# A change to a kernel

A Trainium2 kernel in raw Bass. Each change is traced through the code before it is run; then its result is given, and at the end why.

## The inputs

From the reference program:

~~~python
D_MODEL = 1024
BATCH = 1
SEQ = 256
DEPTH = 1
HEAD_DIM = 64
ROT_DIM = HEAD_DIM // 4
ROPE_THETA = 500000.0
NORM_EPS = 1e-6
NEG_INF = -1e30
BIG = 1e30
A_HEADS = 8
A_BLOCK = 256
A_TOPK = 3
A_QBLOCK = 64
B_HEADS = 8
B_KV_HEADS = 2
B_GROUP = B_HEADS // B_KV_HEADS
CMP_LEN = 32
CMP_STRIDE = 16
CMP_HIDDEN = 256
SLC_BLOCK = 64
SLC_TOPN = 16
WINDOW = 512
B_QBLOCK = 64
PEER_HEADS = 8
PEER_NKEYS = 128
PEER_N = PEER_NKEYS * PEER_NKEYS
PEER_QDIM = 256
PEER_HALF = PEER_QDIM // 2
PEER_TOPK = 16
PEER_CHUNK = 128
A_WIDTH = A_HEADS * HEAD_DIM
B_WIDTH = B_HEADS * HEAD_DIM
B_KV_WIDTH = B_KV_HEADS * HEAD_DIM
N_BRANCH = 2
IN_COLS = 3 * A_WIDTH + B_WIDTH + 6 * B_KV_WIDTH + 3 * B_HEADS + N_BRANCH * D_MODEL
DEPTH_2 = 2
N_MIXERS = 2
N_ATTN_LAYERS = (DEPTH_2 + 1) // 2
N_POOL_LAYERS = DEPTH_2 // 2
GRID_W = 64
EPS = 1e-6
N_HEADS = D_MODEL // HEAD_DIM
N_KV_HEADS = 4
GQA_GROUP = N_HEADS // N_KV_HEADS
Q_BLOCK = 128
ROPE_THETA_2 = 10000.0
ROPE_PAIRS = HEAD_DIM // 4
def setup_inputs(seed=0):
    out = dict(first_inputs(seed))
    for name, value in second_inputs(seed + 1).items():
        if name != "x":
            out[name + "_2"] = value
    return out
def setup_inputs(seed=0):
    import zlib
    import numpy as np
    out = dict(_drawn_inputs(seed))
    spreads = {}
    factors = {'b_merge': 2.994,
     'a_q_g': 4.592,
     'a_k_g': 3.921,
     'b_q_g': 3.898,
     'b_kc_g': 6.066,
     'b_ks_g': 5.519,
     'b_kw_g': 5.397,
     'cmp_pos_k': 4.72,
     'cmp_k_b1': 8.0,
     'cmp_k_b2': 8.0,
     'cmp_v_b1': 5.614,
     'cmp_v_b2': 3.386,
     'attn_norm_2': 4.946,
     'attn_q_gain_2': 8.0,
     'attn_k_gain_2': 7.574,
     'xattn_norm_2': 7.773,
     'mem_norm_2': 5.405,
     'ffn_conv_b_2': 3.004}
    for name, (base, spread) in spreads.items():
        noise = np.random.default_rng([zlib.crc32(name.encode()), seed]).standard_normal(out[name].shape)
        drawn = base * np.exp(spread * noise) if base else spread * noise
        out[name] = __import__('jax').numpy.asarray(drawn.astype(out[name].dtype))
    for name, factor in factors.items():
        out[name] = (out[name] * factor).astype(out[name].dtype)
    return out
~~~

## The kernel

This version passes the check below. Parts that the changes do not touch are left out, as marked.

~~~python
from contextlib import ExitStack
import numpy as np
import concourse.bass as bass
from concourse import mybir
F32 = mybir.dt.float32
F32R = mybir.dt.float32r
U32 = mybir.dt.uint32
BF16 = mybir.dt.bfloat16
ALU = mybir.AluOpType
ACT = mybir.ActivationFunctionType
AXX = mybir.AxisListType.X
P = 128
S = 256
T = S // P
D = 1024
KD = D // P
HD = 64
NEG = -1e30
LOW = -3.0e38
EPS = 1e-6
A_HEADS = B_HEADS = 8
KV_HEADS = 2
N_NORMED = 28
NORMED = N_NORMED * HD
AV, VS, VW, KC, VC, BG = NORMED, NORMED + 512, NORMED + 640, NORMED + 768, NORMED + 896, NORMED + 1024
PROJ = BG + 3 * B_HEADS
N_WIN = -(-PROJ // 512)
CMP_LEN, CMP_STRIDE, CMP_HID = 32, 16, 256
N_CMP = (S - CMP_LEN) // CMP_STRIDE + 1
PEER_HEADS, NKEYS, TOPK = 8, 128, 16
DEPTH2 = 2
N_HEADS, N_KV = 16, 4
QKV = (N_HEADS + 2 * N_KV) * HD
X_HEADS, X_HD = 4, 256
D_FF = 2816
NF = D_FF // P
POOL_WINDOWS = (2, 4, 8, 16)
GRID_W = 64
UNIT_COLS = 1024
RAW = 8
NSPLIT = 4
BEGIN = 2
SCALED = 2
POOL_TOKEN = 3
CAND_ROWS = ((0, 1, TOPK), (1, 3, 8), (4, 4, 4), (8, 8, 1))
N_CAND = sum(n * width for _, n, width in CAND_ROWS)
def weight_units():
    out = [("win", n, q) for n in range(N_WIN) for q in range(4)] + [("mg", c) for c in range(8)]
    out += [("cmp", kv, q) for kv in range(2) for q in range(4)] + [("mg", c) for c in range(8, 16)]
    out += [("up", f) for f in range(KD)] + [("out", k) for k in range(KD)] + [("wq", c) for c in range(16)]
    out += [("xk", 0, c) for c in range(KD)] + [("xv", 0, k) for k in range(KD)]
    out += [("xk", 1, c) for c in range(KD)]
    out += [("qkv", n, q) for n in range(3) for q in range(4)]
    out += [("xv", 1, k) for k in range(KD)]
    for i in range(DEPTH2):
        out += [("wo", k) for k in range(KD)] if i == 0 else [("pool", g) for g in range(2)]
        out += [("xq", i, c) for c in range(KD)] + [("xo", i, k) for k in range(KD)]
        out += [("ffu", i, c) for c in range(2 * NF)] + [("ffd", i, k) for k in range(NF)]
    return out
UNITS = weight_units()
UNIT = {name: n for n, name in enumerate(UNITS)}
CHOICE = UNIT[("wq", 0)]
# ... lines 63 to 69 stand in the diff
    out += [(("mg", g), "a") for g in range(4)]
    out += [(("hid", kv), "d") for kv in range(2)] + [(("mg", 4), "a")]
    out += [(("hidT", kv), "d") for kv in range(2)] + [(("mg", 5), "a")]
    out += [(("c2", kv), "d") for kv in range(2)] + [(("mg", 6), "a")]
    out += [(("kcT",), "d"), (("mg", 7), "a")]
    out += [(("qkt", m), "a") for m in range(7)]
    out += [(("scmp", g), "d") for g in range(KV_HEADS)] + [(("ya", p), "d") for p in range(4)]
    out += [(("pct", m), "a") for m in range(4)] + [(("yb", r), "d") for r in range(4)]
    out += [(("up", f), "d") for f in range(KD)]
    for hp in range(4):
        out += [(("pq", g), "a") for g in (2 * hp, 2 * hp + 1)] + [(("sc", m), "a") for m in (2 * hp, 2 * hp + 1)]
    out += [(("xk", 0, g), "a") for g in range(4)] + [(("ua", e), "a") for e in range(BEFORE)]
    out += [(("et", m), "a") for m in range(3)] + [(("ua", e), "a") for e in range(BEFORE, EARLY)]
    out += [(("xk", 1, g), "a") for g in range(4)]
    out += [(("qkv", n, t), "da"[t]) for n in range(3) for t in range(T)]
    for i in range(DEPTH2):
        if i == 0:
            out += [(("qkt2", m), "a") for m in range(5)] + [(("y2", p), "d") for p in range(8)]
        else:
            out += [(("pm", g), "d") for g in range(4)] + [(("py", t, g), "d") for t in range(T) for g in range(2)]
        out += [(("xq", i, g), "a") for g in range(4)] + [(("yx", i, h), "d") for h in range(X_HEADS)]
        out += [(("ffu", i, f), "d") for f in range(NF)]
    return out
GROUPS = bank_groups()
GROUP = {name: q for q, (name, _) in enumerate(GROUPS)}
RING = 4
def freed(q):
    who = GROUPS[q][1]
    return who, sum(1 for _, w in GROUPS[:q + 1] if w == who)
NORMS = ["norm1", "mem", "norm2", "attn", "x0", "ffn0", "pool", "x1", "ffn1", "final"]
TURNS = ["norm1", "norm2", "mem0", "mem1", "attn", "x0", "ffn0", "x1", "ffn1"]
GAINS_OF = TURNS + ["pool"]
WIDE = ["out", "xv0", "peer", "xv1", "wo", "xo0", "ffd0", "xo1", "ffd1"]
JOBS = {"ab": 0, "self": 24, "x0": 40, "x1": 44}
class Columns:
    def __init__(self, at=0):
        self.at = at
    def take(self, n):
        self.at += n
        return slice(self.at - n, self.at)
SM = Columns()
IDENT, EPSC, GAINS, IOTA = SM.take(P), SM.take(1), SM.take(len(GAINS_OF) * KD), SM.take(NKEYS)
SMALL1 = IOTA.start
CONV, BMERGE, PKEYS = SM.take(DEPTH2 * 2 * NF * 4), SM.take(2 * KD), SM.take(2 * NKEYS)
# ... lines 114 to 118 left out
def block_stack(nc: bass.Bass, x, mem, weights, expert_u, expert_v, small, layer1, band, wide_gains, out):
    with ExitStack() as ctx:
        def sb(name, shape, dt=F32):
            return ctx.enter_context(nc.sbuf_tensor(name, shape, dt))
        def sem(name):
            return ctx.enter_context(nc.semaphore(name))
# ... lines 125 to 129 left out
        early_a = early.enter_context(nc.sbuf_tensor("early_a", [P, EARLY, S], F32))
        early_u = early.enter_context(nc.sbuf_tensor("early_u", [P, 2, UNIT_COLS], F32))
# ... lines 132 to 139 left out
        raw0 = sb("raw0", [P, 4, UNIT_COLS])
# ... lines 141 to 149 left out
        def tensor(scope, name, *dims, dt=F32):
            return scope.enter_context(nc.sbuf_tensor(name, [P, *dims], dt))
# ... lines 152 to 201 left out
        layer.close()
        mask = consts1[:, MASK].rearrange("p (t n) -> p t n", t=T)
        cmask = consts1[:, CMASK].rearrange("p (t n) -> p t n", t=T)
        cany = consts1[:, CANY]
        cpos = consts1[:, CPOS].rearrange("p (v k) -> p v k", v=2)
        cb1 = consts1[:, CB1].rearrange("p (v n) -> p v n", v=2)
        cb2 = consts1[:, CB2].rearrange("p (v n) -> p v n", v=2)
        cw2 = consts1[:, CW2].rearrange("p (v k n) -> p v k n", v=2, k=2)
        kcg = consts1[:, KCG]
        choice = ExitStack()
        Hp = tensor(choice, "Hp", T, D)
        memN = tensor(choice, "memN", T, D)
        memT = tensor(choice, "memT", 2, KD, S, dt=F32R)
        kout = tensor(choice, "kout", KD, S)
        pick = tensor(choice, "pick", 16 * S + T * PEER_HEADS * 2 * NKEYS + 6500)
        c = Columns()
        pq = area(pick, c, 16, S)
        sc = area(pick, c, T, PEER_HEADS, 2, NKEYS)
        srep = area(pick, c, 2, NKEYS)
        v16 = area(pick, c, T, PEER_HEADS, 2, TOPK)
        i16 = area(pick, c, T, PEER_HEADS, 2, TOPK, dt=U32)
        cand = area(pick, c, T, PEER_HEADS, N_CAND)
        crep = area(pick, c, 2, N_CAND)
        tv = area(pick, c, T, PEER_HEADS, TOPK)
        ti = area(pick, c, T, PEER_HEADS, TOPK, dt=U32)
        tab = area(pick, c, 2, T * PEER_HEADS * TOPK, dt=U32)
        ptab = area(pick, c, 4 * T * PEER_HEADS * TOPK // 2, dt=BF16).rearrange("p (a t k h) -> p a t k h", a=4, t=T, k=TOPK)
        at16 = area(pick, c, T * PEER_HEADS * TOPK, dt=BF16).rearrange("p (s n) -> p s n", s=2)
        i16b = area(pick, c, TOPK * T * PEER_HEADS, dt=BF16).rearrange("p (j s t h) -> p j s t h", j=TOPK, s=2, t=T)
        onehot16 = pq[:, :, :].rearrange("p a t -> p (a t)").bitcast(BF16).rearrange("p (j n) -> p j n", j=TOPK)
        ex = area(pick, c, 2, T, TOPK * PEER_HEADS)
        tvk = area(pick, c, T, TOPK, PEER_HEADS)
        gsum = area(pick, c, 2, T, PEER_HEADS)
        hT32 = tensor(choice, "hT32", KD, S)
        memT_flat = f32(memT[:, :, :, :]).rearrange("p a k s -> p a (k s)")
        choice.close()
        first.close()
        run = ExitStack()
        gates = tensor(run, "gates", NKEYS, S)
        run.close()
        eT = raw0[:, 1, 0:3 * S].rearrange("p (k t) -> p k t", k=3)
        hots = raw0[:, 2:4, :].rearrange("p b (w j n) -> p b w j n", w=2, j=4)
        ones = act_e[:, :, :].rearrange("p b (j n) -> p b j n", j=SCALED)
# ... lines 245 to 257 stand in the diff
        H2 = tensor(second, "H2", T, D)
        kv_in = tensor(second, "kv_in", 2, 2048)
        kxT = kv_in[:, 0, :].rearrange("p (k s) -> p k s", k=KD)
        vx = kv_in[:, 1, :].rearrange("p (t d) -> p t d", t=T)
        wideg = tensor(second, "wideg", 2, D)
        bandm = tensor(second, "bandm", 8, S)
        ptmp = tensor(second, "ptmp", 2, 512)
        inner = ExitStack()
        oT = tensor(inner, "oT", 2, KD, S, dt=F32R)
        memT2_flat = f32(oT[:, :, :, :]).rearrange("p a k s -> p (a k s)")
        kout2 = bandm
        qkv = tensor(inner, "qkv", T, QKV)
        qkv_flat = qkv[:, :, :].rearrange("p t n -> p (t n)")
        qxT = qkv_flat[:, 0:KD * S].rearrange("p (k t) -> p k t", k=KD)
        qkT2 = tensor(inner, "qkT2", 12, S)
        rtmp2 = tensor(inner, "rtmp2", T, 4, 8, 2, 16)
        probs2 = tensor(inner, "probs2", 2560)
        c = Columns()
        Pr2, PT2 = area(probs2, c, 3, T, S), area(probs2, c, 2, T, S)
        sq2 = probs2[:, 0:2 * T * 512].rearrange("p (b t n) -> p b t n", b=2, t=T)
        hstat2 = tensor(inner, "hstat2", 3, T, 20)
        inner.close()
        inner = ExitStack()
        ff = tensor(inner, "ff", 2, NF, S, dt=F32R)
        cv = tensor(inner, "cv", 2, 2, S)
        inner.close()
        def head_block(n, end, src, sq, st):
            width = min(512, end - 512 * n)
            heads = slice(8 * n, 8 * n + width // HD)
            return src[:, :, 512 * n:512 * n + width], sq[:, n % 2, :, 0:width], [st[:, w, :, heads] for w in range(3)]
        def head_block1(n):
            return head_block(n, NORMED, projq, sq1, hstat1)
        def head_block2(n):
            return head_block(n, (N_HEADS + N_KV) * HD, qkv, sq2, hstat2)
        park = nc.dram_tensor("parked", (7, P, 2048), F32).ap()
        def sb_raw(u):
            slot = u % RAW
            if u < FIRST2:
                return raw0[:, slot, :] if slot < 4 else raw1a[:, slot - 4, :]
            return raw1b[:, slot, :] if slot < 4 else raw0[:, slot - 4, :]
        in_x, in_x2 = [sem(f"in_x{t}") for t in range(T)], sem("in_x_again")
        in_small, in_more, in_layer1 = sem("in_small"), sem("in_more"), sem("in_layer1")
        in_mem, in_band, in_wide, in_kv = sem("in_mem"), sem("in_band"), sem("in_wide"), sem("in_kv")
        w_landed = [sem(f"w_landed{s}") for s in range(RAW)]
        w_hi, w_freed = sem("w_hi_made"), sem("w_freed")
        w_lo_even, w_lo_odd, w_lo_choice = sem("w_lo_by_vector"), sem("w_lo_by_pool"), sem("w_lo_even_by_pool")
        u_landed = [sem(f"u_landed{s}") for s in range(2)]
        v_landed = [sem(f"v_landed{s}") for s in range(2)]
# ... lines 306 to 312 stand in the diff
        bank_freed = {"a": sem("bank_freed_by_scalar"), "d": sem("bank_freed_by_vector")}
        norm_sq, norm_root, norm_h, norm_t = sem("norm_sq"), sem("norm_root"), sem("norm_h"), sem("norm_t")
        norm_a, norm_d = sem("norm_hi_by_scalar"), sem("norm_lo_by_vector")
        wide_done, wide_out = sem("wide_done"), sem("wide_out")
        head_sq, head_sum, head_root, head_done = sem("head_sq"), sem("head_sum"), sem("head_root"), sem("head_done")
        pads = sem("key_pads_zeroed")
        gate3_done, blocks_done, merged_done = sem("gate3_done"), sem("blocks_done"), sem("merged_done")
        cmp_gelu, cmp_sum, cmp_root = sem("cmp_gelu"), sem("cmp_sum"), sem("cmp_root")
        cmp_key, cmp_less, cmp_exp, cmp_prob = sem("cmp_key"), sem("cmp_less"), sem("cmp_exp"), sem("cmp_prob")
        s_full, s_max, s_exp, s_prob = sem("scores_full"), sem("scores_max"), sem("scores_exp"), sem("scores_prob")
        t_full, t_out, y_full = sem("probsT_full"), sem("probsT_out"), sem("y_full")
        gate_less, gate_exp, ex_done = sem("gate_less"), sem("gate_exp"), sem("experts_done")
        hot_by_d, hot_by_p, hot_by_a = sem("hot_by_vector"), sem("hot_by_pool"), sem("hot_by_scalar")
        ones_made = sem("ones_made")
        hot_full, hot_out = sem("hot_full"), sem("hot_out")
        a_full, a_gelu, a_mul, a_hi = sem("a_full"), sem("a_gelu"), sem("a_times_gates"), sem("a_hi_made")
        a_w, a_v = sem("a_weighted"), sem("a_times_v")
        conv_a, conv_d, conv_s, conv_m = sem("conv_mid"), sem("conv_sum"), sem("conv_silu"), sem("conv_mul")
        pool_hi, pool_lo = sem("pool_hi"), sem("pool_lo")
        pool_done, final_h = sem("pool_done"), sem("final_h")
        chain = sem("vector_chain")
        stored = [sem(f"stored{n}") for n in range(2 * T)]
        def bank(name):
            return PS[4 + GROUP[name] % RING]
        def wait_full(eng, name):
            eng.wait_ge(bank_full, sum(1 for n, _ in GROUPS[:GROUP[name] + 1] if n[0] not in ("ya", "yb", "y2", "yx")))
        def wait_freed(eng, name):
            who, count = freed(GROUP[name])
            eng.wait_ge(bank_freed[who], count)
        def wait_wide(eng, name):
            eng.wait_ge(wide_out, 4 * (WIDE.index(name) + 1))
        def wait_wide_done(eng, name, t):
            eng.wait_ge(wide_done, T * WIDE.index(name) + t + 1)
        def lo_made(u):
            if u % 2:
                return w_lo_odd, u // 2 + 1
            if CHOICE <= u < FIRST2:
                return w_lo_choice, (u - CHOICE) // 2 + 1
            return w_lo_even, u // 2 + 1 - (0 if u < CHOICE else (FIRST2 - CHOICE) // 2)
        def wait_expert_slot(eng, u):
            if u - FIRST2 < 2:
                eng.wait_ge(a_full, NKEYS - 1 - EARLY + u - FIRST2)
            elif u - FIRST2 == 2:
# ... lines 356 to 361 stand in the diff
        def units_to(name):
            kind, at = name[0], name[1:]
            last = {
                "win": lambda: ("win", at[0], 3), "qkv": lambda: ("qkv", at[0], 3), "mg": lambda: ("mg", 2 * at[0] + 1),
                "hid": lambda: ("cmp", at[0], 3), "up": lambda: ("up", at[0]), "pq": lambda: ("wq", 2 * at[0] + 1),
                "xk": lambda: ("xk", at[0], 2 * at[1] + 1), "xq": lambda: ("xq", at[0], 2 * at[1] + 1),
                "ffu": lambda: ("ffu", at[0], 2 * at[1] + 1), "py": lambda: ("pool", 0),
                "out": lambda: ("out", KD - 1), "wo": lambda: ("wo", KD - 1), "xv": lambda: ("xv", at[0], KD - 1),
                "xo": lambda: ("xo", at[0], KD - 1), "ffd": lambda: ("ffd", at[0], NF - 1)}
            return UNIT[last[kind]()] + 1 if kind in last else 0
        def units_of_turn(name):
            first = {"norm1": ("win", 0, 0), "norm2": ("wq", 0), "attn": ("xk", 1, 6), "x": ("xq",), "ffn": ("ffu",)}
            key = first.get(name) or first.get(name[:-1])
            return UNIT[key if name in first else key + (int(name[-1]), 0)] + 3 if key else 0
        def split_word(name):
            return (name[:-1], int(name[-1])) if name[-1].isdigit() else (name,)
        def tok(t):
            return slice(t * P, (t + 1) * P)
        def heads_v(at, h):
            return slice(at - NORMED + h * HD, at - NORMED + (h + 1) * HD)
        def a_jobs():
            for h in range(A_HEADS):
                yield dict(
                    q=lambda t, h=h: [qkT[:, h // 2, tok(t)]], k=[qkT[:, 8 + h, :]], gate=None,
                    v=lambda kt, h=h: [projv[:, kt, heads_v(AV, h)]], rows=slice(HD * (h % 2), HD * (h % 2) + HD), cmp=None,
                    y=("ya", h // 2), first=True, last=h % 2 == 1, dest=[yT[:, :, 0, h // 2, :]])
        def b_jobs():
            for r in range(4):
                for g in range(KV_HEADS):
                    h = 4 * g + r
                    for j, (slot, vat) in enumerate(((16, VS), (18, VW))):
                        yield dict(
                            q=lambda t, r=r: [qkT[:, 4 + r, tok(t)]], k=[qkT[:, slot + g, :]],
                            gate=lambda t, h=h, j=j: gate3[:, t, 3 * h + 1 + j:3 * h + 2 + j],
                            v=lambda kt, g=g, vat=vat: [projv[:, kt, heads_v(vat, g)]], rows=slice(HD * g, HD * g + HD),
                            cmp=(g, h) if j == 0 else None, y=("yb", r), first=j == 0, last=(g, j) == (1, 1),
                            dest=[yT[:, :, 1, r, :]])
        def self_jobs():
            for p in range(8):
                for i in range(2):
                    kv = 2 * (p // 4) + i
                    vat = (N_HEADS + N_KV + kv) * HD
                    yield dict(
                        q=lambda t, p=p: [qkT2[:, p, tok(t)]], k=[qkT2[:, 8 + kv, :]], gate=None,
# ... lines 406 to 436 left out
            parts = []
            if 512 * n < NORMED:
                m = min(end, NORMED)
                parts.append((projq[:, t, 512 * n:m], slice(0, m - 512 * n)))
            if end > NORMED:
                m = max(512 * n, NORMED)
                parts.append((projv[:, t, m - NORMED:end - NORMED], slice(m - 512 * n, end - 512 * n)))
            return parts
        tokens_first = "b (t p) d -> p (b t) d"
        block = ctx.enter_context(nc.Block())
        @block.sync
        def _(sp):
            def load(n, u):
                sp.dma_start(sb_raw(u), weights[n]).then_inc(w_landed[u % RAW], 16)
            def load_turns(n0, n1):
                with sp.Fori(n0 // RAW, n1 // RAW) as i:
                    for s in range(RAW):
                        made, count = lo_made(n0 + s - RAW)
                        sp.wait_ge(made, i * (RAW // 2) + (count - n0 // 2))
                        load(i * RAW + s, n0 + s)
            for t in range(T):
                sp.dma_start(X1[:, t, :], x[0, tok(t), :]).then_inc(in_x[t], 16)
            for u in range(4):
                load(u, u)
            sp.dma_start(smalls[:, SMALL1:], small[:, SMALL1:]).then_inc(in_more, 16)
            sp.dma_start(consts1, layer1).then_inc(in_layer1, 16)
            for u in range(4, RAW):
                load(u, u)
            load_turns(RAW, CHOICE + RAW)
            load_turns(CHOICE + RAW, FIRST2)
            def load_early(e):
                at, n, _ = early_raw(e)
                sp.dma_start(at, expert_u[e]).then_inc(early_landed[n], 16)
            for e in range(BEFORE):
                sp.wait_ge(*lo_made(FIRST2 - RAW + e))
                load_early(e)
            for t in range(T):
                sp.wait_ge(wide_out, 4 * WIDE.index("xv0") + 2 * (t + 1))
                sp.dma_start(park[2][:, t * D:(t + 1) * D], Hp[:, t, :]).then_inc(v_parked[t], 16)
            sp.wait_ge(norm_d, KD * (TURNS.index("mem1") + 1))
            sp.dma_start(park[5:7].rearrange("w p d -> p w d"), memT_flat).then_inc(m_parked, 16)
            sp.wait_ge(w_freed, FIRST2)
            wait_full(sp, ("ua", 0))
            for e in range(BEFORE, EARLY):
# ... lines 481 to 502 stand in the diff
                sp.wait_ge(v_lo, e - 1)
                load_v(e)
            with sp.Fori(EARLY // 2 + 1, PRELOAD) as i:
                for s in range(2):
                    sp.wait_ge(u_lo, i * 2 + (s - 1 - EARLY))
                    sp.dma_start(raw0[:, s, :], expert_u[i * 2 + s]).then_inc(u_landed[s], 16)
                    sp.wait_ge(v_lo, i * 2 + (s - 1))
                    sp.dma_start(raw0[:, 2 + s, :], expert_v[i * 2 + s]).then_inc(v_landed[s], 16)
            sp.wait_ge(x_parked, 16)
            sp.wait_ge(m_parked, 16)
            for i in range(PRELOAD, NKEYS // 2):
                n = i - PRELOAD
                for s in range(2):
                    experts(i * 2 + s, s)
                if n == 0:
                    sp.wait_ge(a_mul, 2 * PRELOAD - 4)
                if n < 4:
                    load(FIRST2 + n, FIRST2 + n)
                elif n < 6:
                    sp.dma_start(X2[:, n - 4, :], park[0][:, (n - 4) * D:(n - 3) * D]).then_inc(in_x2, 16)
                elif n < 10:
                    sp.dma_start(memT2_flat[:, (n - 6) * 1024:(n - 5) * 1024],
                                 park[5 + (n - 6) // 2][:, (n - 6) % 2 * 1024:(n - 6) % 2 * 1024 + 1024]).then_inc(in_memT, 16)
            for s in range(4):
                if s < 2:
                    sp.wait_ge(u_lo, NKEYS - 1 - EARLY + s)
                else:
                    sp.wait_ge(v_lo, NKEYS - 1 + s - 2)
                load(FIRST2 + 4 + s, FIRST2 + 4 + s)
            def load_units(u0, u1):
                for u in range(u0, u1):
                    sp.wait_ge(*lo_made(u - RAW))
                    load(u, u)
            n = FIRST2 + RAW
            sp.wait_ge(k_parked, 16)
            for t in range(T):
                sp.wait_ge(v_parked[t], 16)
            load_units(n, n + RAW)
            sp.dma_start(kv_in[:, :, :], park[1:3].rearrange("w p d -> p w d")).then_inc(in_kv, 16)
            load_units(n + RAW, n + 2 * RAW)
            sp.dma_start(wideg[:, :, :], wide_gains).then_inc(in_wide, 16)
            load_units(n + 2 * RAW, n + 4 * RAW)
            sp.wait_ge(k_parked, 32)
# ... lines 546 to 557 left out
        def _(pe):
# ... lines 559 to 771 left out
                w = tiles_of(weights_of("up", f), k=8)
# ... lines 773 to 781 left out
                hp, t = m // 2, m % 2
                if t == 0:
                    feature_groups(("pq",), ("wq",), range(2 * hp, 2 * hp + 2), HT, "norm2")
                b = open_bank(("sc", m))
                wait_freed(pe, ("pq", 2 * hp + 1))
                for s in range(4):
                    ins = mm(b[:, s * P:(s + 1) * P], pq[:, 4 * hp + s, tok(t)], pkeys[:, s % 2, :], True, True)
                ins.then_inc(bank_full, 1)
                if m == 3:
                    pe.wait_ge(hT_made, 1)
                    turn("mem0", memN)
            feature_groups(("xk", 0), ("xk", 0), range(4), memT, "mem0")
            wide("xv0", ("xv", 0), memT, KD, lambda k: None)
            wait_wide(pe, "xv0")
            turn("mem1", memN)
            def early_step(e, k):
                at, n, turn_of = early_raw(e)
                if k == 0:
                    pe.wait_ge(early_landed[n], 16 * turn_of)
                    state["bank"] = open_bank(("ua", e))
                tokens = hT32 if e < BEFORE else hT32_moved
                ins = mm(state["bank"][:, 0:S], at[:, k * NKEYS:(k + 1) * NKEYS], tokens[:, k, :], k == 0, k == KD - 1)
                if k == KD - 1:
                    ins.then_inc(bank_full, 1)
            state["frees"] = True
            for e in range(BEFORE):
                for k in range(KD):
                    early_step(e, k)
            pe.wait_ge(ex_done, 1)
            for m in range(3):
                b = open_bank(("et", m))
                for t in range(T):
                    src = ex[:, m, t, :] if m < 2 else tvk[:, t, :, :].rearrange("p k h -> p (k h)")
                    ins = pe.transpose(b[:, tok(t)], src, ident)
                ins.then_inc(bank_full, 1)
            for g in range(S // 4):
                pe.wait_ge(hot_by_d, g + 1)
                if g >= 2:
                    pe.wait_ge(hot_out, g - 1)
                for j in range(4):
                    if j == 0:
                        pe.wait_ge(hot_by_a, g + 1)
                    if j == POOL_TOKEN:
                        pe.wait_ge(hot_by_p, g + 1)
# ... lines 826 to 836 stand in the diff
                    pe.wait_ge(a_gelu, e - (1 + EARLY))
                w = tiles_of(lambda part: wsplit[:, s, part, :], k=KD)
                for k in range(KD):
                    ins = mm3(PS[s][:, 0:S], lambda a: w(a)[:, k, :], lambda b: HT[:, b, k, :], k == 0, k == KD - 1)
                ins.then_inc(a_full, 1)
            def times_v(e, s, stop=False, start=False):
                pe.wait_ge(v_lo, e + 1)
                pe.wait_ge(a_w, e + (1 + BEGIN))
                for t in range(T):
                    if stop and t:
                        ins.then_inc(wide_done, 1)
                    for h in range(2):
                        ins = mm3(PS[4 + 2 * t + h][:, :], lambda a: wexp[:, s, a, tok(t)],
                                  lambda b: wsplit[:, 2 + s, b, h * 512:(h + 1) * 512], start, stop, skip_group_check=True)
                ins.then_inc(wide_done if stop else a_v, 1)
            wait_freed(pe, ("ua", EARLY - 1))
            pe.sem_inc(a_v, BEGIN)
            for e in range(EARLY - 1):
                times_v(e, e % 2, start=e == 0)
            pe.wait_ge(hot_out, S // 4)
            times_u(EARLY, 0)
            times_v(EARLY - 1, 1)
            times_u(EARLY + 1, 1)
            times_v(EARLY, 0)
            with pe.Fori(EARLY // 2 + 1, NKEYS // 2) as i:
                for s in range(2):
                    times_u(i * 2 + s, s)
                    times_v(i * 2 + (s - 1), 1 - s)
            times_v(NKEYS - 1, 1, stop=True)
            pe.wait_ge(in_memT, 64)
            def mem_keys(gs):
                for g in gs:
                    pe.wait_ge(wide_out, 4 * WIDE.index("peer") + GROUP["xk", 1, g] % RING + 1)
                    feature_groups(("xk", 1), ("xk", 1), [g], oT)
            mem_keys(range(2))
            turn("attn", H2)
            mem_keys(range(2, 4))
            token_major("qkv", 3, HT, "attn")
            wide("xv1", ("xv", 1), oT, KD, lambda k: None)
            for m in range(5):
                b = open_bank(("qkt2", m))
                pe.wait_ge(head_done, 6 if m < 4 else 7)
                for s in range(2):
                    for t in range(T):
# ... lines 881 to 928 left out
        def _(pool):
# ... lines 930 to 947 left out
            with pool.Fori(0, (NKEYS - EARLY) // 2) as i:
                for s in range(2):
                    pool.wait_ge(u_hi, i * 2 + (s + 1))
                    pool.tensor_tensor(wsplit[:, s, 1, :], raw0[:, s, :], f32(wsplit[:, s, 0, :]), ALU.subtract)\
# ... lines 952 to 957 left out
        def _(act):
# ... lines 959 to 1100 left out
                    for g in (2 * hp, 2 * hp + 1):
                        copy_bank(("pq", g), pq[:, 2 * g:2 * g + 2, :])
                copy_bank(("sc", m), sc[:, t, 2 * hp:2 * hp + 2, :, :].rearrange("p h s n -> p (h s n)"))
            for g in range(4):
                copy_bank(("xk", 0, g), kout[:, 2 * g:2 * g + 2, :])
            wait_freed(act, ("xk", 0, 3))
            act.dma_start(park[1], kout[:, :, :].rearrange("p k s -> p (k s)")).then_inc(k_parked, 16)
            split_to(FIRST2)
            for t in range(T):
                wait_wide_done(act, "xv0", t)
                for h in range(2):
                    act.activation(Hp[:, t, h * 512:(h + 1) * 512], PS[2 * t + h][:, :], ACT.Copy).then_inc(wide_out, 1)
            norm_out("mem1", memT)
            act.wait_ge(gate_less, 1)
            act.activation(tv[:, :, :, :], tv[:, :, :, :], ACT.Exp).then_inc(gate_exp, 1)
            act.wait_ge(w_freed, FIRST2)
            act.wait_ge(hT_made, 1)
            act.activation(hT32_moved[:, :, :], hT32[:, :, :], ACT.Copy).then_inc(hT_moved, 1)
            def early_gelu(e):
                full(("ua", e))
                act.activation(early_a[:, e, :], bank(("ua", e))[:, 0:S], ACT.Gelu_apprx_tanh).then_inc(bank_freed["a"], 1)
            for e in range(BEFORE):
                early_gelu(e)
            wait_first_units_used(act)
            for m in range(3):
                copy_bank(("et", m), eT[:, m, :], S)
            act.wait_ge(x_parked, 16)
            act.wait_ge(k_parked, 16)
            act.wait_ge(m_parked, 16)
            for t in range(T):
                act.wait_ge(v_parked[t], 16)
            wait_freed(act, ("et", 2))
            def scale_ones(g):
                act.wait_ge(ones_made, g + 1)
                if g >= 2:
                    act.wait_ge(hot_full, g - 1)
                for j in range(SCALED):
                    n = 4 * g + j
                    ins = act.activation(hots[:, g % 2, 1, j, :], ones[:, g % 2, j, :], ACT.Copy, scale=eT[:, 2, n:n + 1])
                ins.then_inc(hot_by_a, 1)
            scale_ones(0)
            for g in range(S // 4):
                if g + 1 < S // 4:
                    scale_ones(g + 1)
# ... lines 1145 to 1154 stand in the diff
                act.activation(wsplit[:, slot, 0, :], src, ACT.Copy).then_inc(made, 1)
            def gelu(e, s):
                act.wait_ge(a_full, e + (1 - EARLY))
# ... lines 1158 to 1169 stand in the diff
            with act.Fori(EARLY // 2, NKEYS // 2 - 1) as i:
                for s in range(2):
# ... lines 1172 to 1181 stand in the diff
            split_to(FIRST2 + 2)
            norm_sums("attn", X2, H2, after_wide("peer"))
            split_to(FIRST2 + 4)
            def mem_keys(gs):
                for g in gs:
                    copy_bank(("xk", 1, g), kout2[:, 2 * g:2 * g + 2, :])
            mem_keys(range(2))
            norm_out("attn", HT)
            mem_keys(range(2, 4))
            wait_freed(act, ("xk", 1, 3))
            act.dma_start(park[3], kout2[:, :, :].rearrange("p k s -> p (k s)")).then_inc(k_parked, 16)
            for n in range(3):
                copy_bank(("qkv", n, 1), qkv[:, 1, 512 * n:512 * (n + 1)])
                head_roots(4 + n, ("qkv", n), *head_block2(n))
            split_to(units_to(("xv", 1)) + 2)
            for t in range(T):
                wait_wide_done(act, "xv1", t)
                for h in range(2):
                    act.activation(H2[:, t, h * 512:(h + 1) * 512], PS[2 * t + h][:, :], ACT.Copy).then_inc(wide_out, 1)
            wait_wide(act, "xv1")
            for t in range(T):
                act.dma_start(park[4][:, t * D:(t + 1) * D], H2[:, t, :]).then_inc(v_parked[t], 16)
            for m in range(4):
                copy_bank(("qkt2", m), qkT2[:, 2 * m:2 * m + 2, :], scale=HD ** -0.5)
            copy_keys(("qkt2", 4), qkT2[:, 8:12, :])
            attention("self")
            split_to(units_to(("wo",)) + 2)
            for t in range(T):
                act.wait_ge(v_parked[t], 32)
            for i in range(DEPTH2):
                if i:
                    norm_sums("pool", X2, H2, after_wide("ffd0"))
                    split_to(UNIT["pool", 0] + 3)
                    for g in range(4):
                        full(("pm", g))
                        for c in range(2):
                            ct = 2 * g + c
                            ins = act.activation(oT[:, 0, ct, :], bank(("pm", g))[:, c * S:(c + 1) * S], ACT.Copy,
                                                 scale=gains[:, GAINS_OF.index("pool"), ct:ct + 1])
                        ins.then_inc(pool_hi, 1)
                    split_to(units_to(("py", 0, 1)) + 3)
                norm_sums(f"x{i}", X2, H2, (lambda t: act.wait_ge(pool_done, 2 * (t + 1))) if i else after_wide("wo"))
                split_to(UNIT["xq", i, 0] + 3)
                norm_out(f"x{i}", HT)
# ... lines 1226 to 1253 left out
        def _(dve):
# ... lines 1255 to 1447 left out
                dve.tensor_tensor(tmp, bank(("up", f))[:, :].rearrange("p (b n) -> p b n", b=2), mgate[:, f, :, :],
                                  ALU.mult).then_inc(bank_freed["d"], 1)
# ... lines 1450 to 1542 left out
            for g in range(S // 4):
                if g >= 2:
                    dve.wait_ge(hot_by_a, g - 1)
                dve.tensor_tensor(ones[:, g % 2, :, :], iota.unsqueeze(1).to_broadcast([P, SCALED, NKEYS]),
                                  eT[:, 1, 4 * g:4 * g + SCALED].unsqueeze(2).to_broadcast([P, SCALED, NKEYS]),
# ... lines 1548 to 1550 left out
                dve.tensor_tensor(hots[:, g % 2, 0, :, :], iota.unsqueeze(1).to_broadcast([P, 4, NKEYS]),
                                  eT[:, 0, 4 * g:4 * g + 4].unsqueeze(2).to_broadcast([P, 4, NKEYS]), ALU.is_equal)
# ... lines 1553 to 1558 left out
            dve.sem_inc(a_w, BEGIN)
            def v_second_part(e, s):
                dve.wait_ge(v_hi, e + 1)
                src = v_raw(e) if isinstance(e, int) else raw0[:, 2 + s, :]
                dve.tensor_tensor(wsplit[:, 2 + s, 1, :], src, f32(wsplit[:, 2 + s, 0, :]),
                                  ALU.subtract).then_inc(v_lo, 1)
            def weigh(e, s):
                if isinstance(e, int) and e < EARLY:
                    wait_freed(dve, ("ua", e))
                    dve.wait_ge(hot_out, S // 4)
                    a = early_a[:, e:e + 1, :]
                    if e >= 2:
                        dve.wait_ge(a_w, e + (BEGIN - 1))
                else:
                    dve.wait_ge(a_gelu, e + (1 - EARLY))
                    a = act_e[:, s, :].unsqueeze(1)
                dve.wait_ge(a_v, e + (BEGIN - 1))
# ... lines 1576 to 1582 left out
            dve.wait_ge(v_lo, 1)
            for e in range(EARLY):
                weigh(e, e % 2)
                v_second_part(e + 1, 1 - e % 2)
            with dve.Fori(EARLY // 2, NKEYS // 2 - 1) as i:
# ... lines 1588 to 1590 left out
            weigh(NKEYS - 2, 0)
            v_second_part(NKEYS - 1, 1)
            weigh(NKEYS - 1, 1)
# ... lines 1594 to 1635 left out
                            dve.tensor_tensor(tmp, bank(("py", t, g2))[:, :], wideg[:, 0, cols],
                                              ALU.mult).then_inc(bank_freed["d"], 1)
# ... lines 1638 to 1749 left out
def lay_out(a):
# ... lines 1751 to 1758 left out
    small = np.concatenate(
        [np.eye(P, dtype=np.float32), np.full((P, 1), EPS, np.float32)] + [by_partition(g) for g in gains]
        + [on_all(np.arange(NKEYS, dtype=np.float32)), conv, by_partition(a["b_merge"][0].reshape(-1)), a["peer_k1"][0].T, a["peer_k2"][0].T,
# ... lines 1762 to 1769 left out
    return {
        "x": a["x"], "mem": a["mem_2"],
        "weights": np.stack([units[name] for name in UNITS]),
        "expert_u": a["peer_u"][0].reshape(NKEYS, NKEYS, KD, P).transpose(0, 3, 2, 1).reshape(NKEYS, P, KD * NKEYS),
        "expert_v": a["peer_v"][0].reshape(NKEYS, NKEYS, D),
# ... lines 1775 to 1789 left out
~~~

## The check

Each version is built for the chip and then run in the instruction-level simulator with its race detector on. The run must end, and the outputs must be finite and agree with the reference within bounds. A version can fail by a data race, a semaphore race, a deadlock, NaN or inf, wrong values, a read of memory that it has not written, or a refusal by the build. The simulator fills memory that was never written with NaN and refuses most reads of bytes that still belong to an earlier tile.

## Change 1, to the kernel above

~~~diff
--- before.py
+++ after.py
@@ -63,7 +63,7 @@
 FIRST2 = UNIT[("xk", 1, 0)]
 PRELOAD = 48
 EARLY, BEFORE = 16, 8
-STEP_GROUPS = 60
+V_RING = 10
 def bank_groups():
     out = [(("win", n, t), "da"[t]) for n in range(N_WIN) for t in range(T)]
     out += [(("win2", kv), "d") for kv in range(2)]
@@ -245,13 +245,17 @@
         def early_raw(e):
             if e < BEFORE:
                 return sb_raw(e), e, 1
-            buffers = [(raw0[:, 0, :], 0), (early_u[:, 0, :], BEFORE), (early_u[:, 1, :], BEFORE + 1)]
+            buffers = [(early_u[:, 0, :], BEFORE), (raw0[:, 0, :], 0), (early_u[:, 1, :], BEFORE + 1)]
             at, n = buffers[(e - BEFORE) % 3]
             return at, n, (e - BEFORE) // 3 + (2 if n == 0 else 1)
         def v_raw(e):
             if e == 0:
                 return first_v[:, :]
-            return raw0[:, 0, :] if e == 1 else raw0[:, 2 + e % 2, :]
+            return raw0[:, (2, 3, 1)[(e - 1) % 3] if e < V_RING else 2 + e % 2, :]
+        def v_raw_free(e):
+            if e < V_RING:
+                return e - 2 if e > 3 else 0
+            return max(b for b in range(1, e) if (2, 3, 1)[(b - 1) % 3] == 2 + e % 2 or b >= V_RING and b % 2 == e % 2) + 1
         second = ctx.enter_context(ExitStack())
         raw1b = tensor(second, "raw1b", 4, UNIT_COLS)
         X2 = tensor(second, "X2", T, D)
@@ -306,7 +310,7 @@
         u_hi, u_lo, v_hi, v_lo = sem("u_hi_made"), sem("u_lo_made"), sem("v_hi_made"), sem("v_lo_made")
         x_parked, k_parked, v_parked = sem("x_parked"), sem("k_parked"), [sem(f"v_parked{t}") for t in range(T)]
         m_parked, in_memT = sem("memT_parked"), sem("in_memT")
-        first_v_landed = [sem(f"first_v_landed{e}") for e in range(2)]
+        first_v_landed = [sem(f"first_v_landed{n}") for n in range(4)]
         hT_made, hT_moved = sem("hT_made"), sem("hT_moved")
         early_landed = [sem(f"early_landed{n}") for n in range(BEFORE + 2)]
         bank_full = sem("bank_full")
@@ -356,6 +360,12 @@
                 eng.wait_ge(a_v, BEGIN + NKEYS - 1)
             else:
                 wait_wide_done(eng, "peer", T - 1)
+        def v_turn(e):
+            if e == 0:
+                return first_v_landed[0], 16
+            if e < V_RING:
+                return first_v_landed[1 + (e - 1) % 3], 16 * ((e - 1) // 3 + 1)
+            return v_landed[e % 2], 16 * ((e - V_RING) // 2 + 1)
         def wait_first_units_used(eng):
             for u in (CHOICE - 2, FIRST2 - 2, FIRST2 - 1):
                 eng.wait_ge(*lo_made(u))
@@ -481,22 +491,21 @@
                 if e >= BEFORE + 3:
                     wait_full(sp, ("ua", e - 3))
                 load_early(e)
-            sp.dma_start(v_raw(0), expert_v[0]).then_inc(first_v_landed[0], 16)
-            wait_full(sp, ("ua", EARLY - 2))
-            sp.dma_start(v_raw(1), expert_v[1]).then_inc(first_v_landed[1], 16)
+            sp.dma_start(v_raw(0), expert_v[0]).then_inc(v_turn(0)[0], 16)
             def load_u(e):
                 sp.dma_start(raw0[:, e % 2, :], expert_u[e]).then_inc(u_landed[e % 2], 16)
             def load_v(e):
-                sp.dma_start(v_raw(e), expert_v[e]).then_inc(v_landed[e % 2], 16)
+                sp.dma_start(v_raw(e), expert_v[e]).then_inc(v_turn(e)[0], 16)
             sp.wait_ge(hot_full, S // 4)
-            load_v(2)
-            load_v(3)
-            load_u(EARLY + 1)
-            sp.wait_ge(v_lo, 2)
-            load_u(EARLY)
-            for e in range(4, EARLY + 2):
-                sp.wait_ge(v_lo, e - 1)
+            for e in range(1, EARLY + 2):
+                if v_raw_free(e):
+                    sp.wait_ge(v_lo, v_raw_free(e))
                 load_v(e)
+                if e == 4:
+                    wait_full(sp, ("ua", EARLY - 1))
+                    load_u(EARLY)
+                if e == V_RING + 2:
+                    load_u(EARLY + 1)
             def experts(e, s):
                 sp.wait_ge(u_lo, e - 1 - EARLY)
                 load_u(e)
@@ -826,11 +835,13 @@
                     ins = pe.matmul(PS[g % 2][:, j:512:4], hots[:, g % 2, 0, j, :], hots[:, g % 2, 1, j, :],
                                     start=True, stop=True)
                 ins.then_inc(hot_full, 1)
-                for n in range((EARLY - BEFORE) * KD):
-                    if n * STEP_GROUPS // ((EARLY - BEFORE) * KD) == g:
+                for n in range((EARLY - BEFORE - 1) * KD):
+                    if n * (S // 4) // ((EARLY - BEFORE - 1) * KD) == g:
                         if n == 0:
                             pe.wait_ge(hT_moved, 1)
                         early_step(BEFORE + n // KD, n % KD)
+            for k in range(KD):
+                early_step(EARLY - 1, k)
             def times_u(e, s):
                 pe.wait_ge(u_lo, e + (1 - EARLY))
                 if not isinstance(e, int) or e >= EARLY + 2:
@@ -1145,10 +1156,11 @@
                 act.wait_ge(hot_full, g + 1)
                 act.activation(gates[:, :, 4 * g:4 * g + 4], PS[g % 2][:, :].rearrange("p (i t) -> p i t", t=4),
                                ACT.Copy).then_inc(hot_out, 1)
-                for e in range(BEFORE, EARLY):
-                    if ((e - BEFORE + 1) * KD - 1) * STEP_GROUPS // ((EARLY - BEFORE) * KD) + 1 == g:
+                for e in range(BEFORE, EARLY - 2):
+                    if ((e - BEFORE + 1) * KD - 1) * (S // 4) // ((EARLY - BEFORE - 1) * KD) + 1 == g:
                         early_gelu(e)
             act.wait_ge(hot_out, S // 4)
+            early_gelu(EARLY - 2)
             def first_part(landed, turn, used, count, made, slot, src):
                 act.wait_ge(landed, turn)
                 act.wait_ge(used, count)
@@ -1158,12 +1170,13 @@
                 act.wait_ge(a_w, e + (BEGIN - 1))
                 act.activation(act_e[:, s, :], PS[s][:, 0:S], ACT.Gelu_apprx_tanh).then_inc(a_gelu, 1)
             act.wait_ge(w_freed, FIRST2)
-            wait_full(act, ("ua", EARLY - 1))
             for e in range(2):
-                act.wait_ge(first_v_landed[e], 16)
+                if e == 1:
+                    early_gelu(EARLY - 1)
+                act.wait_ge(*v_turn(e))
                 act.activation(wsplit[:, 2 + e, 0, :], v_raw(e), ACT.Copy).then_inc(v_hi, 1)
             for e in range(2, EARLY + 1):
-                first_part(v_landed[e % 2], 16 * (e // 2), a_v, BEGIN + e - 1, v_hi, 2 + e % 2, v_raw(e))
+                first_part(*v_turn(e), a_v, BEGIN + e - 1, v_hi, 2 + e % 2, v_raw(e))
                 if e == EARLY // 2 + 2:
                     first_part(u_landed[0], 16, a_mul, EARLY // 2, u_hi, 0, raw0[:, 0, :])
             first_part(u_landed[1], 16, a_mul, EARLY, u_hi, 1, raw0[:, 1, :])
@@ -1172,10 +1185,10 @@
                     e = i * 2 + s
                     gelu(e, s)
                     first_part(u_landed[s], i * 16 + (32 - 8 * EARLY), a_full, i * 2 + (s + 1 - EARLY), u_hi, s, raw0[:, s, :])
-                    first_part(v_landed[1 - s], i * 16 + (0 if s == 0 else 16), a_v, i * 2 + (s + BEGIN), v_hi, 3 - s,
+                    first_part(v_landed[1 - s], i * 16 + (16 if s == 0 else 32) - 8 * V_RING, a_v, i * 2 + (s + BEGIN), v_hi, 3 - s,
                                raw0[:, 3 - s, :])
             gelu(NKEYS - 2, 0)
-            first_part(v_landed[1], 8 * NKEYS - 16, a_v, NKEYS - 2 + BEGIN, v_hi, 3, raw0[:, 3, :])
+            first_part(v_landed[1], 8 * (NKEYS - V_RING), a_v, NKEYS - 2 + BEGIN, v_hi, 3, raw0[:, 3, :])
             limit[0] = len(UNITS)
             split_to(FIRST2 + 1)
             gelu(NKEYS - 1, 1)
~~~

### Trace

1. Hunks in order.
   - `STEP_GROUPS` gives way to `V_RING = 10`.
   - `early_raw` swaps its first two buffers, `early_u[:, 0]` and `raw0[:, 0]`.
   - `v_raw` cycles `raw0` slots 2, 3, 1 for e 1..9, and `v_raw_free` gives a `v_lo` count.
   - `first_v_landed` grows from 2 to 4 semaphores.
   - `v_turn` gives a semaphore and count for each v load.
   - The sync queue reloads v 1..17, and u 16 and u 17, in a new order.
   - PE spreads ua 8..14 over 64 groups and runs ua 15 after them.
   - ACT runs `early_gelu` 14 and 15 outside the loop and drops `wait_full(act, ("ua", EARLY - 1))`.
   - The first-part counts on `v_landed` change.

2. `early_raw`, by hand.
   - e=8, 11, 14 use `early_u` 0 with n=8, turns 1, 2, 3. e=10, 13 use `early_u` 1 with n=9, turns 1, 2.
   - e=9, 12, 15 use `raw0` slot 0 with n=0, turns 2, 3, 4; turn 1 of n=0 belongs to e=0.
   - Reuse: e=11 is loaded after ua 8 is full, 12 after ua 9, 13 after ua 10, 14 after ua 11 and 15 after ua 12, by `wait_full(sp, ("ua", e - 3))`. e=9 follows `wait_full(sp, ("ua", 0))`, and e=0 was the last reader of slot 0.
   - Each reload follows the previous reader of its buffer, so no two DMAs share a semaphore in flight.

3. PE spread: `n * 64 // 56` over n 0..55.
   - n=0 gives g 0, n=7 gives 8, n=32 gives 36 and n=55 gives 62. All 56 steps are issued, and ua 15 follows the loop.
   - ACT gelu points: e=8 at g 9, e=9 at 18, e=10 at 27, e=11 at 36, e=12 at 45, e=13 at 54. Each is one group after the last matmul of its e.
   - Four ring banks: ua 12 reuses the bank of ua 8, ua 15 that of ua 11. Could PE and ACT lock? ua 12 opens at g 36 and gelu 8 stands at g 9. ua 15 needs gelu 11, at g 36, while PE is past g 63. Neither side waits for the other in a circle. The body of `open_bank` is left out.
   - `bank_freed["a"]` is still raised in order 8..15.

4. Slot 1 of `raw0` holds `eT`, and slots 2 and 3 hold `hots`. Can v 1, 2, 3 land on live data?
   - The loads follow `sp.wait_ge(hot_full, S // 4)`. PE raises `hot_full` for g=63 after waiting `hot_by_d`, `hot_by_a` and `hot_by_p` at 64, and those follow the readers of `eT`. The Trainium skill states that matmuls complete in program order, so `hots` is read out too. This closes.

5. Reuse among the v loads.
   - Slots: e=1, 4, 7 in 2; e=2, 5, 8 in 3; e=3, 6, 9 in 1; from 10 on, 2 for even and 3 for odd.
   - For e=4..9, `v_lo >= e - 2` means v e-3 was read by DVE, and `v_second_part` waits `v_hi`, so ACT has read it as well.
   - `v_raw_free` from 10: e=10 gives 8 (last user 7), 11 gives 9 (user 8), 12 gives 11 (user 10), 13 gives 12 (user 11).
   - The first clause has no bound on b. For e=14, b=13 gives `(2,3,1)[0]` = 2, so 14 is returned where 13 would do; e=15 gives 15 the same way. 16 gives 15 and 17 gives 16.
   - Does the stricter wait hang? `v_lo` 14 is v 13, which was loaded earlier; it follows `weigh(12)`, which needs `a_v` 13, that is `times_v(10)`. Nothing there needs v 14. It is late but safe.

6. u loads.
   - `load_u(16)` at e==4 writes slot 0 after `wait_full(sp, ("ua", EARLY - 1))`; ua 15 is that slot's last reader.
   - `load_u(17)` at e==12 writes slot 1 after `v_lo >= 11`; v 9, its last tenant, is done at 10.
   - ACT asks for u 16 at e=10 and u 17 after e=16. SP reaches both loads on v counts ACT has by then passed, so there is no ring of waits.

7. Counts.
   - `v_turn`: e=1 gives 16, 4 gives 32, 9 gives 48; e=10 and 11 give 16 on `v_landed` 0 and 1, 16 and 17 give 64.
   - ACT's loop at i=8: s=0 wants 128+16-80 = 64 for v 17, and s=1 wants 128+32-80 = 80 for v 18, the first load of SP's loop on `v_landed[0]`. These match.
   - Last: v 127 is 16*((117)//2+1) = 944, and `8 * (NKEYS - V_RING)` = 944.
   - u counts are unchanged: i=8 wants 32 for u 18, its second load on that semaphore.
   - Every second load on a semaphore follows the consumption of the first, so the skill's warning on two DMAs sharing one semaphore is met.

8. The removed `wait_full(act, ("ua", EARLY - 1))`. ACT now writes `wsplit[:, 2, 0, :]` with v 0 while ua 15 may still run. What lies under that slot?
   - The allocation lines are left out. The waits are suggestive: u slot 0 is written after `a_mul` 8 and slot 1 after `a_mul` 16, which fits `early_a` (16 × 256 words) lying under slots 0 and 1. `early_u`, next in order, is 2048 words, the size of slot 2; `hT32_moved`, also 2048 words and written only after `w_freed` reaches `FIRST2`, would fit slot 3.
   - With that layout, slot 2 was last read by ua 14 (`early_u` 0) and ua 13 (`early_u` 1), and `early_gelu(EARLY - 2)` waits for ua 14 to be full. The swapped buffers put ua 15 on `raw0`. The low part of slot 2 follows `v_hi`.
   - Slot 3 is first written by v 1, after `early_gelu(EARLY - 1)` has waited for ua 15, the last read of `hT32_moved`. The order is consistent; the exact addresses stay unseen.

9. Start of the expert phase.
   - PE's `wait_freed(pe, ("ua", EARLY - 1))` needs gelu 15, which ACT issues after v 0. v 0 needs only `first_v`, loaded after the early loads, so PE proceeds.
   - Could `times_v(0)` hit a ring bank still being read? That wait covers all four banks 4..7.
   - `weigh(15)` waits for its own gelu through `wait_freed(dve, ("ua", e))`.

10. Weighing. The riskiest new access is the v 0 write into slot 2 beside ua 15; `early_gelu(EARLY - 2)` closes it on the inferred layout. Loads into slot 1 are closed by `hot_full`. Counts agree at first, middle and last trips, and no cycle of waits was found. The two added semaphores are small growth. The forecast is that the check is passed, with the unseen allocation as the remaining doubt.

Verdict before the run: it passes the check (chance of passing: 85 in 100).

### Result

The version passed the check. It also gave the right result on a Trainium2 chip.

## Why change 1 passed

A near version failed with a data race:

~~~text
RaceCondition: Single-core race (core 0)
WRITE(raw0) without proper synchronization with prior op WRITE(raw0) that updates first_v_landed3 to 48, but this WRITE only waited on first_v_landed3 >= 32. Both are SDMA packets (numbered per (queue, engine) ring, over the whole run, in the order their producers registered them): prior is packets on HWDGE queue of SP (qSPDynamicHW) engines 0,1,2,3,4,5,6,7,8,9,10,11,12,13,14,15 (#129 on engine 0); current is packets on HWDGE queue of SP (qSPDynamicHW) engines 0,1,2,3,4,5,6,7,8,9,10,11,12,13,14,15 (#131 on engine 0): same ring (engine 0), but no packet from #129 up to (not including) #131 carr [cut]
[cut]
~~~

From that version to this one:

~~~diff
--- before.py
+++ after.py
@@ -505,5 +505,5 @@
                     wait_full(sp, ("ua", EARLY - 1))
                     load_u(EARLY)
-                if e == V_RING:
+                if e == V_RING + 2:
                     load_u(EARLY + 1)
             def experts(e, s):
~~~

The easiest place to break is `raw0` slot 1. It holds v 3, v 6 and v 9 in turn, and then u 17 through `load_u(EARLY + 1)`. The load of v 9 raises `first_v_landed[3]` to 48.

In this version `load_u(EARLY + 1)` is issued at `if e == V_RING + 2:`, so at e = 12. Just before it, the sync queue waits for `v_lo` at `v_raw_free(12)`, which is 11. That count means v 0 to v 10 have been split. v 9 had therefore landed, and ACT and DVE had read it, before u 17 overwrites the slot.

The near version issued the same load at e = 10, behind a wait for `v_raw_free(10)`, which is 8. That covers only v 0 to v 7. The newest tenant of slot 1 known to have landed was v 6, at 32. The message says exactly this: the earlier write takes `first_v_landed3` to 48, while the later one waited only for 32.

Both writes are on the SP queue. The Trainium skill page on DMA says two DMAs on one engine or queue are not ordered, and that only the full semaphore count shows landing. The code sets the counts, the skill page gives the rule, and the message names the pair.

The trace in hindsight. The forecast was right. Step 6 decided it: "`load_u(17)` at e==12 writes slot 1 after `v_lo >= 11`; v 9, its last tenant, is done at 10". The recount agrees, and this is the margin that the near version lacked.

Step 10 is false in "Loads into slot 1 are closed by `hot_full`". That wait closes only v 3; v 6 and v 9 rest on `v_lo` 4 and 7, and u 17 on `v_lo` 11. Step 10 also ranked v 0 into `wsplit` slot 2 as riskiest, away from the place where the near version failed.

Step 8 rested on a guessed layout of left-out allocations, and step 3 could not see the body of `open_bank`. The pass settles both doubts for this version, though not the addresses themselves.

To carry over. When a change puts DMA loads of several streams into one buffer slot, work out for each load which load last filled that slot and check that the wait before it covers that load's landing and its readers. Issue order on one queue does not order the two writes.
